# A change to a kernel

A Trainium2 kernel in Tile for eight cores. Each change is traced through the code before it is run; then its result is given, and at the end why.

## The inputs

From the reference program:

~~~python
D_MODEL = 1024
BATCH = 1
SEQ = 2048
DEPTH = 1
N_MEM = 256
MIX_WIDTH = D_MODEL
CONV_WIDTH = MIX_WIDTH // 2
CONV_GROUPS = 8
CONV_K = 3
GLA_HEADS = 4
GLA_DV = (MIX_WIDTH - CONV_WIDTH) // GLA_HEADS
GLA_DK = GLA_DV // 2
GLA_K_TOTAL = GLA_HEADS * GLA_DK
GLA_V_TOTAL = GLA_HEADS * GLA_DV
GLA_LOWRANK = 16
GLA_GATE_NORM = 16.0
GLA_CHUNK = 64
XA_HEADS = 4
XA_HEAD_DIM = D_MODEL // XA_HEADS
D_FF = 4 * D_MODEL
EPS = 1e-6
SPLITS = [CONV_WIDTH, CONV_WIDTH, CONV_WIDTH,
          GLA_K_TOTAL, GLA_K_TOTAL, GLA_V_TOTAL, GLA_V_TOTAL,
          GLA_LOWRANK, GLA_LOWRANK]
W_IN_COLS = int(sum(SPLITS))
kernel_name = "hybrid_conv_gla_memxattn_encoder_block"
_drawn_inputs = setup_float32
def setup_float32(seed: int = 0) -> dict:
    key = jax.random.key(0)
    ks = jax.random.split(key, 24)
    L, D = DEPTH, D_MODEL
    nrm = lambda k, shape, fan_in: jax.random.normal(k, shape, jnp.float32) * (fan_in ** -0.5)
    gain = lambda k, shape: 1.0 + 0.01 * jax.random.normal(k, shape, jnp.float32)
    bias = lambda k, shape: 0.1 * jax.random.normal(k, shape, jnp.float32)
    return {
        "x": jax.random.normal(ks[0], (BATCH, SEQ, D), jnp.float32),
        "mem": jax.random.normal(ks[1], (BATCH, N_MEM, D), jnp.float32),
        "mix_norm": gain(ks[2], (L, D)),
        "w_in": nrm(ks[3], (L, D, W_IN_COLS), D),
        "conv_w": nrm(ks[4], (L, CONV_K, CONV_WIDTH), CONV_K),
        "conv_norm": gain(ks[5], (L, CONV_WIDTH)),
        "w_af": nrm(ks[6], (L, GLA_LOWRANK, GLA_K_TOTAL), GLA_LOWRANK),
        "b_af": bias(ks[7], (L, GLA_K_TOTAL)),
        "w_ab": nrm(ks[8], (L, GLA_LOWRANK, GLA_K_TOTAL), GLA_LOWRANK),
        "b_ab": bias(ks[9], (L, GLA_K_TOTAL)),
        "gla_norm": gain(ks[10], (L, GLA_DV)),
        "w_out": nrm(ks[11], (L, MIX_WIDTH, D), MIX_WIDTH),
        "xa_norm": gain(ks[12], (L, D)),
        "mem_norm": gain(ks[13], (L, D)),
        "w_xq": nrm(ks[14], (L, D, D), D),
        "w_xkv": nrm(ks[15], (L, D, 2 * D), D),
        "w_xo": nrm(ks[16], (L, D, D), D),
        "mlp_norm": gain(ks[17], (L, D)),
        "w_up": nrm(ks[18], (L, D, D_FF), D),
        "w_down": nrm(ks[19], (L, D_FF, D), D_FF),
        "final_norm": gain(ks[20], (D,)),
    }
def setup_float32(seed=0):
    import zlib
    import numpy as np
    out = dict(_drawn_inputs(seed))
    spreads = {}
    factors = {'mix_norm': 4.293,
     'conv_norm': 8.0,
     'b_af': 5.133,
     'b_ab': 4.993,
     'gla_norm': 8.0,
     'xa_norm': 8.0,
     'mem_norm': 8.0,
     'mlp_norm': 7.247,
     'final_norm': 5.925}
    for name, (base, spread) in spreads.items():
        noise = np.random.default_rng([zlib.crc32(name.encode()), seed]).standard_normal(out[name].shape)
        drawn = base * np.exp(spread * noise) if base else spread * noise
        out[name] = __import__('jax').numpy.asarray(drawn.astype(out[name].dtype))
    for name, factor in factors.items():
        out[name] = (out[name] * factor).astype(out[name].dtype)
    return out
def setup_inputs():
    return {k: jnp.asarray(v).astype(jnp.bfloat16) for k, v in setup_float32(0).items()}
~~~

## The kernel

This version passes the check below.

~~~python
import numpy as np
import concourse.bass as bass
import concourse.tile as tile
from concourse import mybir
from concourse.libnrt import PhysicalAddress, get_dma_mask_from_physical, logical_to_physical_core_id
BF = mybir.dt.bfloat16
F32 = mybir.dt.float32
FH = mybir.dt.float16
AF = mybir.ActivationFunctionType
OP = mybir.AluOpType
AX = mybir.AxisListType
ET = mybir.EngineType
EPS = 1e-6
NENG = 8
GROUPS = [list(range(8))]
def input_shard_spec():
    return {}
def bcast(ap, n):
    return ap.unsqueeze(len(ap.shape)).to_broadcast(list(ap.shape) + [n])
def kernel(tc, ins, outs):
    nc = tc.nc
    V, S, G, PE = nc.vector, nc.scalar, nc.gpsimd, nc.tensor
    out = outs[0] if isinstance(outs, (list, tuple)) else outs
    pid = nc.partition_id()
    import ml_dtypes
    bf = ml_dtypes.bfloat16
    sidx = np.arange(128)[:, None]
    cidx = np.arange(128)[None, :]
    u16 = lambda a: np.ascontiguousarray(a).view(np.uint16)
    cst_np = np.concatenate([
        u16(np.eye(128, dtype=np.float16)), u16(np.eye(128, dtype=bf)), u16(np.ones((128, 128), dtype=bf)),
        u16(np.kron(np.eye(2), np.ones((64, 64))).astype(bf)),
        (sidx <= cidx).astype(np.uint16),
        u16(((sidx <= cidx) * 1.0 - (sidx < 64)).astype(np.float16)),
        u16(((sidx < cidx) * 1.0 - (sidx < 64)).astype(np.float16)),
        u16(np.concatenate([sidx < 64, sidx >= 64], axis=1).astype(np.float16))], axis=1)
    pm = np.zeros((8, 128, 36), np.float32)
    for r in range(8):
        for j in range(8):
            pm[r, :, 0 + j] = j < r
            pm[r, :, 8 + j] = j < r
            pm[r, :, 16 + j] = j > r
            pm[r, :, 24 + j] = j > r
        pm[r, 0, 32] = r > 0
        pm[r, 1, 32] = r < 7
    t_cst = nc.inline_tensor(cst_np, name="cstk")
    t_pm = nc.inline_tensor(pm, name="cpm")
    x = ins["x"][0]
    mem = ins["mem"][0]
    W = {k: ins[k][0].rearrange("(k p) n -> p k n", p=128)
         for k in ("w_in", "w_out", "w_xq", "w_xkv", "w_xo", "w_up", "w_down")}
    from contextlib import ExitStack
    with ExitStack() as es:
        cst = es.enter_context(tc.tile_pool(name="cst", bufs=1))
        wp = es.enter_context(tc.tile_pool(name="wp", bufs=8))
        big = es.enter_context(tc.tile_pool(name="big", bufs=1))
        wk = es.enter_context(tc.tile_pool(name="wk", bufs=2))
        ps = es.enter_context(tc.tile_pool(name="ps", bufs=8, space=bass.MemoryType.PSUM))
        es.enter_context(tc.manual_schedule(engines={ET.PE, ET.Activation, ET.DVE, ET.Pool, ET.SP}))
        def psum(shape, dt=F32, name="bank"):
            return ps.tile(shape, dt, tag="bank", name=name)
        xt = big.tile([128, 2, 1024], BF, tag="k4", bufs=8, name="xt")
        xh = big.tile([2, 1024], BF, name="xh")
        ck = cst.tile([128, 898], mybir.dt.uint16, name="ck")
        S.dma_start(out=ck[:], in_=t_cst[:])
        idh = ck[:, 0:128].bitcast(FH)
        ident, ones, blk1 = (ck[:, i * 128:i * 128 + 128].bitcast(BF) for i in (1, 2, 3))
        maskt = ck[:, 512:640]
        cum = [ck[:, 640 + dd * 128:768 + dd * 128].bitcast(FH) for dd in range(2)]
        halves = ck[:, 896:898].bitcast(FH)
        for b in range(2):
            nc.sync.dma_start(out=xt[:, b, :], in_=x[bass.ds(pid * 256 + b * 128, 128), :])
        xv = x.rearrange("(r t) d -> r t d", r=8)
        prow = cst.tile([8, 128], BF, name="prow")
        prow2 = cst.tile([24, 128], BF, name="prow2")
        prow3 = cst.tile([17, 128], BF, name="prow3")
        def rows(ap1d):
            return ap1d.rearrange("(k p) -> k p", p=128)
        S.dma_start(out=prow[0:8, :], in_=rows(ins["mix_norm"][0]))
        wab = cst.tile([33, 512], BF, name="wab")
        V.memset(wab[:], 0.0)
        epst = cst.tile([128, 1], F32, name="epst")
        V.memset(epst[:], EPS)
        lnst = cst.tile([128, 1], F32, name="lnst")
        V.memset(lnst[:], -float(np.log(16.0)))
        S.dma_start(out=wab[0:16, 0:256], in_=ins["w_af"][0])
        S.dma_start(out=wab[16:32, 256:512], in_=ins["w_ab"][0])
        S.preload_act_table_set("natural_log_exp_and_others")
        off = 0
        G.dma_start(out=wab[32:33, 0:256], in_=ins["b_af"][0:1, :])
        G.dma_start(out=wab[32:33, 256:512], in_=ins["b_ab"][0:1, :])
        pmt = cst.tile([128, 36], F32, name="pmt")
        for nm, n in (("mem_norm", 8), ("conv_w", 12), ("conv_norm", 4), ("gla_norm", 1), ("xa_norm", 8), ("mlp_norm", 8)):
            src = ins[nm][0]
            if nm == "conv_w":
                src = src.rearrange("j d -> (j d)")
            G.dma_start(out=prow2[off:off + n, :] if off < 24 else prow3[off - 24:off - 24 + n, :], in_=rows(src))
            off += n
            if nm == "conv_norm":
                G.dma_start(out=xh[0:1, :], in_=xv[bass.ds((pid + 7) % 8, 1), 255, :])
                G.dma_start(out=xh[1:2, :], in_=xv[bass.ds((pid + 1) % 8, 1), 0, :])
                G.dma_start(out=pmt[:], in_=t_pm[bass.ds(pid, 1), :, :].rearrange("a p f -> (a p) f"))
        def wchunk(key, k0, k1, c0, c1, eng=nc.sync):
            n = (k1 - k0) * (c1 - c0)
            t = wp.tile([128, n], BF, tag="w", name="w_" + key)
            v = t[:].rearrange("p (k n) -> p k n", k=k1 - k0)
            eng.dma_start(out=v, in_=W[key][:, k0:k1, c0:c1])
            return v
        wlr = cst.tile([128, 8, 32], BF, name="wlr")
        nc.sync.dma_start(out=wlr[:], in_=W["w_in"][:, :, 3072:3104])
        w_qk = wchunk("w_in", 0, 8, 1536, 2048)
        memt = big.tile([128, 2, 1024], BF, tag="k4", bufs=8, name="memt")
        nc.sync.dma_start(out=memt[:], in_=mem.rearrange("(b p) d -> p b d", p=128))
        w_v = wchunk("w_in", 0, 8, 2048, 2560)
        wkv = cst.tile([128, 8, 256], BF, name="wkv")
        nc.sync.dma_start(out=wkv[:, :, 0:128], in_=W["w_xkv"][:, :, bass.ds(pid * 128, 128)])
        nc.sync.dma_start(out=wkv[:, :, 128:256], in_=W["w_xkv"][:, :, bass.ds(pid * 128 + 1024, 128)])
        w_cu = wchunk("w_in", 0, 8, 1024, 1536)
        w_cc = wchunk("w_in", 0, 8, 512, 1024)
        w_cb = wchunk("w_in", 0, 8, 0, 512)
        cfk = cst.tile([128, 32], F32, name="cfk")
        V.memset(cfk[:], 1.0)
        V.memset(cfk[:, 0:32:8], 0.0)
        rallf = big.tile([128, 8, 264], F32, tag="k8a", name="rall")
        rall = rallf[:].bitcast(BF)
        kva = big.tile([128, 8, 512], FH, tag="k8b", name="kva")
        ex = ExitStack()
        cc = ex.enter_context(tc.collective(replica_groups=GROUPS, shared_outs=[rallf[:], kva[:]], sems=2))
        warm = cst.tile([128, 512], BF, name="warm")
        V.memset(warm[:], 0.0)
        pw = psum([128, 512])
        for i in range(13):
            PE.matmul(pw[:], lhsT=warm[:, 0:128], rhs=warm[:], start=True, stop=True)
        gf = cst.tile([128, 64], F32, name="gf")
        g_mix, g_mem, g_conv, g_gla = gf[:, 0:8], gf[:, 12:20], gf[:, 32:36], gf[:, 36:37]
        g_xa, g_mlp = gf[:, 37:45], gf[:, 45:53]
        def sumsq(xap, n, width, on_act):
            junk = wk.tile([128, 1024], BF, tag="w2k", name="junk", bufs=6)
            ss = wk.tile([128, 1], F32, tag="ss", name="ss", bufs=4)
            if on_act:
                S.activation(junk[:n, :width], xap, AF.Square, accum_out=ss[:n])
            else:
                V.scalar_tensor_tensor(junk[:n, :width], xap, 1.0, xap, OP.mult, OP.mult, accum_out=ss[:n])
            return ss
        def rstd(ss, n, width):
            S.activation(ss[:n], ss[:n], AF.Ln, scale=1.0 / width, bias=epst[:n])
            S.activation(ss[:n], ss[:n], AF.Exp, scale=-0.5)
        def trans_T(xs):
            pa_, pb_ = psum([128, 5, 128], FH), psum([128, 3, 128], FH)
            for k in range(8):
                PE.transpose(pa_[:, k, :] if k < 5 else pb_[:, k - 5, :], xs[:, k * 128:k * 128 + 128], idh)
            return pa_, pb_
        def evac_T(p, dst, g):
            V.tensor_tensor(dst[:, 0:5, :], p[0][:], bcast(g[:, 0:5], 128), OP.mult)
            for k in range(5, 8):
                S.activation(dst[:, k, :], p[1][:, k - 5, :], AF.Copy, scale=g[:, k:k + 1])
        hT = big.tile([128, 8, 258], FH, tag="k4", bufs=8, name="hT")
        ss0 = sumsq(xt[:, 0, :], 128, 1024, True)
        ss1 = sumsq(xt[:, 1, :], 128, 1024, False)
        rstd(ss0, 128, 1024)
        rstd(ss1, 128, 1024)
        xs_, px = [], []
        for b, ss in ((0, ss0), (1, ss1)):
            xs = wk.tile([128, 1024], FH, tag="w2k", name="xs", bufs=6)
            V.tensor_scalar(xs[:], xt[:, b, :], ss[:], None, OP.mult)
            px.append(trans_T(xs))
        p_g = psum([128, 8], BF)
        PE.transpose(p_g[:], prow[:], ident[0:8, 0:8])
        V.tensor_copy(gf[:, 0:8], p_g[:])
        for b in range(2):
            evac_T(px[b], hT[:, :, 1 + b * 128:129 + b * 128], g_mix)
        def proj(p_ap, w, c0, n, rhs, nk=8):
            for k in range(nk):
                PE.matmul(p_ap, lhsT=w[:, k, c0:c0 + n], rhs=rhs(k), start=(k == 0), stop=(k == nk - 1))
        own = lambda k: hT[:, k, 1:257]
        full = lambda k: hT[:, k, :]
        plr = psum([32, 256])
        proj(plr[:], wlr, 0, 32, own)
        lr = big.tile([33, 256], BF, name="lr")
        V.memset(lr[32:33, :], 1.0)
        S.copy(lr[0:32, :], plr[:])
        pk = psum([128, 2, 256])
        proj(pk[:, 0, :], w_qk, 256, 128, own)
        s16 = 1.0 / 16.0
        pz = [psum([128, 512]) for b in range(2)]
        for b in range(2):
            PE.matmul(pz[b][:], lhsT=lr[:, b * 128:b * 128 + 128], rhs=wab[:], start=True, stop=True)
        gw = big.tile([128, 8, 512], F32, tag="k16a", name="gw")
        la, mn = gw[:, 0:2, :], gw[:, 2:4, :]
        dgw = gw[:, 4:8, :].rearrange("p a b -> p (a b)").bitcast(FH).rearrange("p (j c) -> p j c", c=128)
        lah = big.tile([128, 2, 512], FH, name="lah")
        proj(pk[:, 1, :], w_qk, 384, 128, own)
        mss = [None, None]
        V.tensor_scalar(mn[:, 1, :], pz[1][:], 0.0, None, OP.min)
        S.activation(la[:, 0, :], pz[0][:], AF.Abs)
        V.tensor_scalar(mn[:, 0, :], pz[0][:], 0.0, None, OP.min)
        S.activation(la[:, 1, :], pz[1][:], AF.Abs)
        S.activation(la[:, 0, :], la[:, 0, :], AF.Exp, scale=-1.0)
        S.activation(la[:, 1, :], la[:, 1, :], AF.Exp, scale=-1.0)
        mss[0] = sumsq(memt[:, 0, :], 128, 1024, False)
        S.activation(la[:, 0, :], la[:, 0, :], AF.Ln, bias=1.0)
        S.activation(la[:, 1, :], la[:, 1, :], AF.Ln, bias=1.0)
        for b in range(2):
            V.tensor_tensor(lah[:, b, :], mn[:, b, :], la[:, b, :], OP.subtract)
        mss[1] = sumsq(memt[:, 1, :], 128, 1024, False)
        kT = big.tile([128, 2, 256], FH, name="kT")
        qT = big.tile([128, 2, 256], FH, name="qT")
        S.copy(kT[:], pk[:])
        pq = psum([128, 2, 256])
        for t in range(2):
            proj(pq[:, t, :], w_qk, t * 128, 128, own)
        vt = big.tile([128, 2, 512], FH, name="vt")
        pv_ = [psum([128, 512]) for b in range(2)]
        def vproj(b, k0, k1):
            for k in range(k0, k1):
                PE.matmul(pv_[b][:], lhsT=hT[:, k, 1 + b * 128:129 + b * 128], rhs=w_v[:, k, :], start=(k == 0), stop=(k == 7))
        vproj(0, 0, 4)
        ppc = [psum([128, 4, 128]) for dd in range(2)]
        phs = psum([128, 8, 2])
        for dd in range(2):
            for t in range(2):
                for b in range(2):
                    fs = slice(dd * 256 + t * 128, dd * 256 + t * 128 + 128)
                    PE.matmul(ppc[dd][:, t * 2 + b, :], lhsT=lah[:, b, fs], rhs=cum[dd], start=True, stop=True)
                    PE.matmul(phs[:, dd * 4 + t * 2 + b, :], lhsT=lah[:, b, fs], rhs=halves, start=True, stop=True)
        ek = big.tile([128, 4, 256], F32, tag="k4", bufs=8, name="ek")
        eq = big.tile([128, 4, 256], F32, tag="k4", bufs=8, name="eq")
        kd = big.tile([128, 4, 256], BF, name="kd")
        qd = big.tile([128, 4, 256], BF, name="qd")
        kd8 = kd[:].rearrange("p i (b t) -> p (i b) t", b=2)
        a12 = cst.tile([128, 8, 2], F32, name="a12")
        a1, a2 = a12[:, :, 0], a12[:, :, 1]
        dcy = cst.tile([128, 8], F32, name="dcy")
        hs_ = cst.tile([128, 8, 2], F32, name="hs_")
        def edir(dst, dd, sign):
            S.activation(dst[:, dd * 2:dd * 2 + 2, :].rearrange("p a b -> p (a b)"), ppc[dd][:].rearrange("p a b -> p (a b)"),
                         AF.Exp, scale=s16 * sign * (1 - 2 * dd))
        for dd in range(2):
            edir(ek, dd, -1)
            V.tensor_tensor(kd[:, dd * 2:dd * 2 + 2, :], kT[:], ek[:, dd * 2:dd * 2 + 2, :], OP.mult)
        S.copy(hs_[:], phs[:])
        S.activation(a12[:], hs_[:], AF.Exp, scale=s16)
        ssh = sumsq(xh[:], 2, 1024, True)
        rstd(mss[0], 128, 1024)
        rstd(mss[1], 128, 1024)
        rstd(ssh, 2, 1024)
        mxs = []
        for b in range(2):
            xs = wk.tile([128, 1024], FH, tag="w2k", name="xs", bufs=6)
            V.tensor_scalar(xs[:], memt[:, b, :], mss[b][:], None, OP.mult)
            mxs.append(xs)
        V.tensor_tensor(dcy[:], a1, a2, OP.mult)
        xhs = big.tile([2, 1024], FH, name="xhs")
        V.tensor_scalar(xhs[:], xh[:], ssh[:2], pmt[0:2, 32:33], OP.mult, OP.mult)
        vproj(0, 4, 8)
        vproj(1, 0, 8)
        kdt = big.tile([128, 8, 128], BF, name="kdt")
        pkt = [psum([128, 4, 128], BF) for dd in range(2)]
        for i in range(8):
            PE.transpose(pkt[i // 4][:, i % 4, :], kd8[:, i, :], ident)
        S.copy(vt[:, 0, :], pv_[0][:])
        S.copy(kdt[:, 4:8, :], pkt[1][:])
        S.copy(vt[:, 1, :], pv_[1][:])
        V.tensor_copy(kdt[:, 0:4, :], pkt[0][:])
        mT = big.tile([128, 8, 256], FH, tag="k4", bufs=8, name="mT")
        p_g = psum([128, 24], BF)
        PE.transpose(p_g[:], prow2[:], ident[0:24, 0:24])
        pm_ = [trans_T(mxs[0])]
        p_h = psum([128, 8, 2], FH)
        for k in range(8):
            PE.transpose(p_h[:, k, :], xhs[:, k * 128:k * 128 + 128], idh[0:2, 0:2])
        V.tensor_copy(gf[:, 12:36], p_g[:])
        V.tensor_tensor(hT[:, :, 0:258:257], p_h[:], bcast(g_mix, 2), OP.mult)
        S.activation(qT[:], pq[:], AF.Copy, scale=0.125)
        evac_T(pm_[0], mT[:, :, 0:128], g_mem)
        for dd in range(2):
            edir(eq, dd, 1)
            sl = slice(dd * 2, dd * 2 + 2)
            G.tensor_tensor(qd[:, sl, :], qT[:], eq[:, sl, :], OP.mult)
        U = big.tile([128, 8, 128], F32, tag="k4", bufs=8, name="U")
        payf = big.tile([128, 264], F32, name="pay")
        pay = payf[:, 0:256].bitcast(BF)
        logd = payf[:, 256:264]
        G.memset(logd[:, 4:8], 0.0)
        V.tensor_reduce(logd[:, 0:4], hs_[:].rearrange("p (i b) h -> p i (b h)", b=2), AX.X, OP.add)
        for dd in range(2):
            pu = psum([128, 4, 128])
            for j in range(4):
                i = dd * 4 + j
                t, b = j // 2, j % 2
                for e in range(2):
                    h = t * 2 + e
                    PE.matmul(pu[e * 64:e * 64 + 64, j, :], lhsT=kdt[:, i, e * 64:e * 64 + 64],
                              rhs=vt[:, b, h * 128:h * 128 + 128], start=True, stop=True)
            usc = a2 if dd == 0 else a1
            V.tensor_tensor(U[:, dd * 4:dd * 4 + 4, :], pu[:], bcast(usc[:, dd * 4:dd * 4 + 4], 128), OP.mult)
            for t in range(2):
                i0 = dd * 4 + t * 2
                near, far = (i0, i0 + 1) if dd == 0 else (i0 + 1, i0)
                o = (dd * 2 + t) * 128
                V.scalar_tensor_tensor(pay[:, o:o + 128], U[:, near, :], dcy[:, far:far + 1], U[:, far, :], OP.mult, OP.add)
        inc = cc.remote_dma_broadcast_einops(rallf[:], payf[:], remote_sem=cc.sems[0], repeat="R p f -> S p R f")
        cc.wait_inc(cc.sems[0], inc, acquire=[rallf[:]])
        w_g = wchunk("w_in", 0, 8, 2560, 3072, G)
        pm_.append(trans_T(mxs[1]))
        evac_T(pm_[1], mT[:, :, 128:256], g_mem)
        yT = big.tile([128, 8, 256], FH, tag="k4", bufs=8, name="yT")
        conv_yc = [None, None]
        def conv_mm(t):
            pcu = psum([128, 258])
            proj(pcu[:], w_cu, t * 128, 128, full)
            cu = wk.tile([128, 258], FH, tag="w1k", name="cu", bufs=8)
            S.copy(cu[:], pcu[:])
            pcc = psum([128, 258])
            proj(pcc[:], w_cc, t * 128, 128, full)
            hp = wk.tile([128, 258], F32, tag="w1k", name="hp", bufs=8)
            V.tensor_tensor(hp[:], pcc[:], cu[:], OP.mult)
            acc = wk.tile([128, 256], F32, tag="w1k", name="acc", bufs=8)
            V.tensor_scalar(acc[:], hp[:, 0:256], gf[:, 20 + t:21 + t], None, OP.mult)
            V.scalar_tensor_tensor(acc[:], hp[:, 1:257], gf[:, 24 + t:25 + t], acc[:], OP.mult, OP.add)
            V.scalar_tensor_tensor(acc[:], hp[:, 2:258], gf[:, 28 + t:29 + t], acc[:], OP.mult, OP.add)
            pcb = psum([128, 256])
            proj(pcb[:], w_cb, t * 128, 128, own)
            if t % 2 == 0:
                conv_yc[t // 2] = wk.tile([128, 2, 256], F32, tag="w2k", name="yc", bufs=6)
            V.tensor_tensor(conv_yc[t // 2][:, t % 2, :], pcb[:], acc[:], OP.mult)
        csq = [None, None]
        def conv_sq(h):
            yc = conv_yc[h]
            sq = wk.tile([128, 2, 256], BF, tag="w1k", name="sq", bufs=8)
            S.activation(sq[:], yc[:], AF.Square)
            csq[h] = sq
        def conv_norm(h):
            yc, sq = conv_yc[h], csq[h]
            pss = psum([128, 512])
            PE.matmul(pss[:], lhsT=blk1, rhs=sq[:].rearrange("p a b -> p (a b)"), start=True, stop=True)
            l = wk.tile([128, 2, 256], F32, tag="w2k", name="rl", bufs=6)
            lf = l[:].rearrange("p a b -> p (a b)")
            S.activation(lf, pss[:], AF.Ln, scale=1.0 / 64, bias=epst[:])
            S.activation(lf, lf, AF.Exp, scale=-0.5)
            for t2 in range(2):
                t = h * 2 + t2
                V.scalar_tensor_tensor(yT[:, t, :], yc[:, t2, :], g_conv[:, t:t + 1], l[:, t2, :], OP.mult, OP.mult)
        def mem_kv():
            kv = big.tile([128, 512], FH, name="kv")
            pkm = psum([128, 512])
            proj(pkm[:, 0:256], wkv, 0, 128, lambda k: mT[:, k, :])
            for b in range(2):
                for k in range(8):
                    PE.matmul(pkm[:, 256 + b * 128:384 + b * 128], lhsT=mT[:, k, b * 128:b * 128 + 128], rhs=wkv[:, k, 128:256],
                              start=(k == 0), stop=(k == 7))
            S.copy(kv[:], pkm[:])
            inc = cc.remote_dma_broadcast_einops(kva[:], kv[:], remote_sem=cc.sems[1], repeat="R p f -> S p R f")
            cc.wait_inc(cc.sems[1], inc, acquire=[kva[:]])
        sg = big.tile([128, 4, 256], FH, name="sg")
        def gate(h):
            pg = psum([128, 2, 256])
            for t2 in range(2):
                proj(pg[:, t2, :], w_g, (h * 2 + t2) * 128, 128, own)
            e_ = wk.tile([128, 2, 256], F32, tag="w2k", name="eg", bufs=6)
            S.activation(e_[:], pg[:], AF.Exp, scale=-1.0)
            S.activation(e_[:], e_[:], AF.Ln, bias=1.0)
            S.activation(e_[:], e_[:], AF.Exp, scale=-1.0)
            V.scalar_tensor_tensor(sg[:, h * 2:h * 2 + 2, :], pg[:], g_gla, e_[:], OP.mult, OP.mult)
        po = [None, None]
        def intra(e):
            sl = slice(e * 64, e * 64 + 64)
            pa = [psum([128, 2, 2, 128]) for dd in range(2)]
            for dd in (1, 0):
                for b in range(2):
                    for t in range(2):
                        PE.matmul(pa[dd][:, b, t, :], lhsT=kd8[sl, dd * 4 + t * 2 + b, :],
                                  rhs=qd[sl, dd * 2 + t, b * 128:b * 128 + 128], start=True, stop=True)
            at = wk.tile([128, 2, 2, 128], FH, tag="w1k", name="at", bufs=8)
            S.copy(at[:], pa[1][:])
            V.copy_predicated(at[:].rearrange("p b t c -> p (b t) c"), maskt.unsqueeze(1).to_broadcast([128, 4, 128]),
                              pa[0][:].rearrange("p b t c -> p (b t) c"))
            return at
        def intra_o(e, ats):
            po[e] = psum([128, 2, 2, 128], name=f"po{e}")
            for b in range(2):
                for t in range(2):
                    h = t * 2 + e
                    first = b == 0 and t == 0
                    PE.matmul(po[e][:, t, b, :], lhsT=vt[:, b, h * 128:h * 128 + 128], rhs=ats[:, b, t, :],
                              start=first, stop=False, skip_group_check=not first)
        Sst = big.tile([128, 4, 128], F32, name="Sst")
        Sb = big.tile([128, 8, 128], BF, name="Sb")
        wgt = cst.tile([128, 32], F32, name="wgt")
        def weights():
            lall = cst.tile([128, 32], F32, name="lall")
            incl = cst.tile([128, 32], F32, name="incl")
            ld = rallf[:, :, 256:260]
            lall3 = lall[:].rearrange("p (i j) -> p i j", j=8)
            incl3 = incl[:].rearrange("p (i j) -> p i j", j=8)
            pm3 = pmt[:, 0:32].rearrange("p (i j) -> p i j", j=8)
            V.tensor_tensor(lall3, ld.rearrange("p j i -> p i j"), pm3, OP.mult)
            V.tensor_tensor_scan(incl[:], cfk[:], lall[:], 0.0, OP.mult, OP.add)
            V.tensor_tensor(lall3[:, 0:2, :], incl3[:, 0:2, 7:8].to_broadcast([128, 2, 8]), incl3[:, 0:2, :], OP.subtract)
            V.tensor_tensor(lall3[:, 2:4, :], incl3[:, 2:4, :], lall3[:, 2:4, :], OP.subtract)
            S.activation(wgt[:], lall[:], AF.Exp, scale=s16)
            V.tensor_tensor(wgt[:], wgt[:], pmt[:, 0:32], OP.mult)
        def diags(i):
            for n, j in enumerate(range(0, 7) if i < 2 else range(1, 8)):
                V.tensor_scalar(dgw[:, i * 7 + n, :], idh, wgt[:, i * 8 + j:i * 8 + j + 1], None, OP.mult)
        pS = []
        def combine():
            p = psum([128, 4, 128])
            pS.append(p)
            for i in range(4):
                for n, j in enumerate(range(0, 7) if i < 2 else range(1, 8)):
                    PE.matmul(p[:, i, :], lhsT=dgw[:, i * 7 + n, :], rhs=rall[:, j, i * 128:i * 128 + 128],
                              start=(n == 0), stop=(n == 6))
        def states(i):
            dd = i // 2
            ssc = a1 if dd == 0 else a2
            n0, n1 = (i * 2, i * 2 + 1) if dd == 0 else (i * 2 + 1, i * 2)
            V.scalar_tensor_tensor(Sst[:, i, :], pS[0][:, i, :], dcy[:, n0:n0 + 1], U[:, n0, :], OP.mult, OP.add)
            S.activation(Sb[:, n0, :], pS[0][:, i, :], AF.Copy, scale=ssc[:, n0:n0 + 1])
            S.activation(Sb[:, n1, :], Sst[:, i, :], AF.Copy, scale=ssc[:, n1:n1 + 1])
        def inter(e):
            sl = slice(e * 64, e * 64 + 64)
            for b in range(2):
                for t in range(2):
                    for dd in range(2):
                        PE.matmul(po[e][:, t, b, :], lhsT=Sb[sl, dd * 4 + t * 2 + b, :],
                                  rhs=qd[sl, dd * 2 + t, b * 128:b * 128 + 128], start=False, stop=(dd == 1),
                                  skip_group_check=not (b == 0 and t == 0))
        def gla_sq(e):
            sq = wk.tile([128, 512], BF, tag="w1k", name="sq", bufs=8)
            S.activation(sq[:], po[e][:].rearrange("p t b c -> p (t b c)"), AF.Square)
            return sq
        def gla_out(e, sq):
            pof = po[e][:].rearrange("p t b c -> p (t b c)")
            pss = psum([128, 512])
            PE.matmul(pss[:], lhsT=ones, rhs=sq[:], start=True, stop=True)
            l = wk.tile([128, 512], F32, tag="w2k", name="rl", bufs=6)
            S.activation(l[:], pss[:], AF.Ln, scale=1.0 / 128, bias=epst[:])
            S.activation(l[:], l[:], AF.Exp, scale=-0.5)
            on = wk.tile([128, 2, 256], FH, tag="w1k", name="on", bufs=8)
            V.tensor_tensor(on[:].rearrange("p a b -> p (a b)"), pof, l[:], OP.mult)
            V.tensor_tensor(yT[:, 4 + e:8:2, :], on[:], sg[:, e:4:2, :], OP.mult)
        conv_mm(0)
        conv_mm(1)
        mem_kv()
        w_o = [wchunk("w_out", 0, 4, 0, 1024, G), wchunk("w_out", 4, 8, 0, 1024, G)]
        gfin = cst.tile([128, 1024], BF, name="gfin")
        G.dma_start(out=gfin[:], in_=ins["final_norm"][:].unsqueeze(0).to_broadcast([128, 1024]))
        w_q2 = [wchunk("w_xq", 0, 8, 512 * i, 512 * i + 512, G) for i in range(2)]
        w_xo = [wchunk("w_xo", 0, 8, 512 * i, 512 * i + 512, G) for i in range(2)]
        w_up = [wchunk("w_up", 0, 8, 512 * i, 512 * i + 512) for i in range(8)]
        w_dn = [wchunk("w_down", 4 * i, 4 * i + 4, 0, 1024) for i in range(8)]
        conv_sq(0)
        weights()
        conv_mm(2)
        p_g = psum([128, 18], BF)
        PE.transpose(p_g[:, 0:17], prow3[:], ident[0:17, 0:17])
        V.tensor_copy(gf[:, 36:53], p_g[:, 0:17])
        conv_norm(0)
        diags(0)
        diags(1)
        conv_mm(3)
        at0 = intra(0)
        diags(2)
        diags(3)
        conv_sq(1)
        gate(0)
        combine()
        for i in range(4):
            states(i)
        conv_norm(1)
        intra_o(0, at0)
        at1 = intra(1)
        gate(1)
        intra_o(1, at1)
        xx = big.tile([128, 16, 256], F32, tag="k16b", name="xx")
        x1, x2 = xx[:, 0:8, :], xx[:, 8:16, :]
        h2 = big.tile([128, 8, 256], BF, tag="k4", bufs=8, name="h2")
        sq1 = big.tile([128, 8, 256], BF, tag="k4", bufs=8, name="sq1")
        pwo = {}
        def wout_part(b, h, ks, first=False, last=False):
            bs = slice(b * 128, b * 128 + 128)
            if first:
                pwo[b, h] = psum([128, 4, 128], name=f"pwo{b}{h}")
            p = pwo[b, h]
            for m in range(4):
                mm = h * 4 + m
                if first:
                    PE.matmul(p[:, m, :], lhsT=xt[:, b, mm * 128:mm * 128 + 128], rhs=ident, start=(m == 0), stop=False,
                              skip_group_check=m > 0)
                for k in ks:
                    PE.matmul(p[:, m, :], lhsT=w_o[k // 4][:, k % 4, mm * 128:mm * 128 + 128], rhs=yT[:, k, bs],
                              start=False, stop=last and k == ks[-1], skip_group_check=m > 0)
        inter(0)
        sq_a = gla_sq(0)
        inter(1)
        sq_b = gla_sq(1)
        wout_part(0, 0, range(4), first=True)
        gla_out(0, sq_a)
        wout_part(0, 1, range(4), first=True)
        gla_out(1, sq_b)
        wout_part(1, 0, range(4), first=True)
        wout_part(1, 1, range(4), first=True)
        for b in range(2):
            for h in range(2):
                wout_part(b, h, (4, 6))
        for b in range(2):
            bs = slice(b * 128, b * 128 + 128)
            for h in range(2):
                wout_part(b, h, (5, 7), last=True)
                p = pwo[b, h]
                hs = slice(h * 4, h * 4 + 4)
                V.tensor_tensor(h2[:, hs, bs], p[:], bcast(g_xa[:, hs], 128), OP.mult)
                S.activation(sq1[:, hs, bs], p[:], AF.Square)
                S.copy(x1[:, hs, bs], p[:])
        x2b = big.tile([128, 8, 256], BF, tag="k4", bufs=8, name="x2b")
        h3 = big.tile([128, 8, 256], BF, tag="k4", bufs=8, name="h3")
        sq2 = big.tile([128, 8, 256], BF, tag="k4", bufs=8, name="sq2")
        oT = big.tile([128, 8, 256], BF, tag="k4", bufs=8, name="oT")
        q2 = big.tile([128, 8, 256], BF, tag="k4", bufs=8, name="q2")
        x2t = big.tile([128, 2, 1024], BF, tag="k4", bufs=8, name="x2t")
        r2 = cst.tile([128, 2], F32, name="r2")
        rq, pr, mx, sm, psc, ppt, prT = {}, {}, {}, {}, {}, {}, {}
        half = lambda b: slice(b * 128, b * 128 + 128)
        def xq(b, h):
            p = psum([128, 4, 128])
            for m in range(4):
                proj(p[:, m, :], w_q2[h], m * 128, 128, lambda k: h2[:, k, half(b)])
            S.copy(q2[:, h * 4:h * 4 + 4, half(b)], p[:])
        def stat(b):
            pst = psum([128, 2])
            for k in range(8):
                PE.matmul(pst[:, 0:1], lhsT=sq1[:, k, half(b)], rhs=ones[:, 0:1], start=(k == 0), stop=(k == 7))
            rq[b] = wk.tile([128, 2], F32, tag="rq", name="rq")
            S.activation(rq[b][:, 1:2], pst[:, 0:1], AF.Ln, scale=1.0 / 1024, bias=epst[:])
            S.activation(rq[b][:, 0:1], rq[b][:, 1:2], AF.Exp, scale=-0.5, bias=lnst[:])
            V.tensor_scalar(rq[b][:, 1:2], rq[b][:, 0:1], -1.0, None, OP.mult)
        def scores(b, h2_, soft=True):
            if h2_ == 0:
                pr[b] = wk.tile([128, 4, 256], BF, tag="w2k", name="pr", bufs=6)
                mx[b] = wk.tile([128, 4], F32, tag="mx", name="mx")
                sm[b] = wk.tile([128, 4], F32, tag="sm", name="sm")
            p = psum([128, 2, 256])
            psc[b, h2_] = p
            for e in range(2):
                h = h2_ * 2 + e
                for t in range(2):
                    PE.matmul(p[:, e, :], lhsT=q2[:, h * 2 + t, half(b)], rhs=kva[:, h * 2 + t, 0:256], start=(t == 0), stop=(t == 1))
            if soft:
                softmax(b, h2_)
        def softmax(b, h2_):
            p = psc[b, h2_]
            hs = slice(h2_ * 2, h2_ * 2 + 2)
            V.tensor_reduce(mx[b][:, hs], p[:], AX.X, OP.max)
            V.tensor_scalar(mx[b][:, hs], mx[b][:, hs], rq[b][:, 1:2], None, OP.mult)
            for e in range(2):
                h = h2_ * 2 + e
                S.activation(pr[b][:, h, :], p[:, e, :], AF.Exp, bias=mx[b][:, h:h + 1], scale=rq[b][:, 0:1], accum_out=sm[b][:, h:h + 1])
        def softnorm(b):
            V.reciprocal(sm[b][:], sm[b][:])
            for h in range(4):
                V.tensor_scalar(pr[b][:, h, :], pr[b][:, h, :], sm[b][:, h:h + 1], None, OP.mult)
        def pT(b):
            ppt = [psum([128, 4, 128], BF) for i in range(2)]
            prT[b] = wk.tile([128, 8, 128], BF, tag="w2k", name="prT", bufs=6)
            for h in range(4):
                for mt in range(2):
                    PE.transpose(ppt[h // 2][:, (h % 2) * 2 + mt, :], pr[b][:, h, mt * 128:mt * 128 + 128], ident)
            for i in range(2):
                V.tensor_copy(prT[b][:, i * 4:i * 4 + 4, :], ppt[i][:])
        def pv(b):
            for hh in range(2):
                p = psum([128, 4, 128])
                for m in range(4):
                    j = hh * 4 + m
                    for mt in range(2):
                        PE.matmul(p[:, m, :], lhsT=kva[:, j, 256 + mt * 128:384 + mt * 128], rhs=prT[b][:, (j // 2) * 2 + mt, :],
                                  start=(mt == 0), stop=(mt == 1))
                if hh == 0:
                    S.copy(oT[:, hh * 4:hh * 4 + 4, half(b)], p[:])
                else:
                    V.tensor_copy(oT[:, hh * 4:hh * 4 + 4, half(b)], p[:])
        def xo(b, h):
            p = psum([128, 4, 128])
            for m in range(4):
                proj(p[:, m, :], w_xo[h], m * 128, 128, lambda k: oT[:, k, half(b)])
            hs, bs = slice(h * 4, h * 4 + 4), half(b)
            V.tensor_tensor(x2[:, hs, bs], p[:], x1[:, hs, bs], OP.add)
            V.tensor_tensor(h3[:, hs, bs], x2[:, hs, bs], bcast(g_mlp[:, hs], 128), OP.mult)
            S.copy(x2b[:, hs, bs], x2[:, hs, bs])
            S.activation(sq2[:, hs, bs], x2[:, hs, bs], AF.Square)
        actt = [big.tile([128, 16, 256], BF, tag="k8" + "ab"[i], name=f"act{i}") for i in range(2)]
        def relu2(p, dst):
            ru = wk.tile([128, 512], BF, tag="w1k", name="ru", bufs=8)
            S.activation(ru[:], p[:].rearrange("p a b -> p (a b)"), AF.Relu)
            r3 = ru[:].rearrange("p (a b) -> p a b", a=p.shape[1])
            V.tensor_tensor(dst, r3, r3, OP.mult)
        upp = {}
        def up_half(c, b, m0, m1):
            if m0 == 0:
                upp[c, b] = psum([128, 4, 128], name="upp")
            p = upp[c, b]
            for m in range(m0, m1):
                proj(p[:, m, :], w_up[c], m * 128, 128, lambda k: h3[:, k, half(b)])
            if m1 == 4:
                relu2(p, actt[0][:, c * 4:c * 4 + 4, half(b)])
        xq(0, 0)
        stat(0)
        xq(0, 1)
        xq(1, 0)
        scores(0, 0)
        scores(0, 1)
        softnorm(0)
        xq(1, 1)
        scores(1, 0, False)
        pT(0)
        scores(1, 1, False)
        pv(0)
        stat(1)
        softmax(1, 0)
        xo(0, 0)
        softmax(1, 1)
        softnorm(1)
        xo(0, 1)
        pT(1)
        up_half(0, 0, 0, 2)
        pv(1)
        up_half(0, 0, 2, 4)
        xo(1, 0)
        xo(1, 1)
        up_half(1, 0, 0, 4)
        up_half(0, 1, 0, 4)
        up_half(1, 1, 0, 4)
        for c in range(2, 8):
            for mp in range(2):
                p = psum([128, 2, 256])
                for m in range(2):
                    proj(p[:, m, :], w_up[c], (mp * 2 + m) * 128, 128, lambda k: h3[:, k, :])
                j = c * 4 + mp * 2
                relu2(p, actt[j // 16][:, j % 16:j % 16 + 2, :])
            if c == 2:
                for b in range(2):
                    pst = psum([128, 2])
                    for k in range(8):
                        PE.matmul(pst[:, 0:1], lhsT=sq2[:, k, half(b)], rhs=ones[:, 0:1], start=(k == 0), stop=(k == 7))
                    V.tensor_scalar(r2[:, b:b + 1], pst[:, 0:1], 1.0 / 1024, EPS, OP.mult, OP.add)
                    pt = psum([128, 8, 128], BF)
                    for k in range(8):
                        PE.transpose(pt[:, k, :], x2b[:, k, half(b)], ident)
                    S.copy(x2t[:, b, :], pt[:].rearrange("p a b -> p (a b)"))
                V.reciprocal(r2[:], r2[:])
        ex.close()
        fin = big.tile([128, 2, 1024], BF, tag="k4", bufs=8, name="fin")
        gat = [big.tile([128, 8, 1024], BF, tag="k16" + "ab"[b], name=f"gat{b}") for b in range(2)]
        ov = out[0].rearrange("(r b p) d -> b p r d", r=8, b=2)
        cc = es.enter_context(tc.collective(replica_groups=GROUPS, shared_outs=[gat[0][:], gat[1][:]], sems=3))
        def gather(b, parts):
            for arm in tc.SwitchCoreId([ET.Pool, ET.SP], n=512):
                me = arm.logical % 8
                dst = logical_to_physical_core_id(arm.logical % 128 - me, arm.node_id_4, trn_type="TRN2")
                pa = PhysicalAddress.from_phys(dst)
                free = get_dma_mask_from_physical(arm.pa.phys, dst)
                eng = [e for e in range(16) if free >> e & 1][:NENG]
                for c0, c1, sem in parts:
                    cc.remote_dma(gat[b][:, me, c0:c1], fin[:, b, c0:c1], remote_sem=cc.sems[sem], pid=pa.pnc,
                                  routing_id=pa.rid, dma_engine_mask=sum(1 << e for e in eng))
                if me == 0:
                    for c0, c1, sem in parts:
                        cc.wait_inc(cc.sems[sem], 8 * NENG, acquire=[gat[b][:, :, c0:c1]])
                        nc.sync.dma_start(out=ov[b][:, :, c0:c1], in_=gat[b][:, :, c0:c1])
        for b in range(2):
            y = [wk.tile([128, 512], F32, tag="w2k", name=f"y{h}", bufs=6) for h in range(2)]
            ss = wk.tile([128, 2], F32, tag="fss", name="fss")
            for h in range(2):
                cs = slice(h * 512, h * 512 + 512)
                p = psum([128, 512])
                for k in range(32):
                    PE.matmul(p[:], lhsT=actt[k // 16][:, k % 16, half(b)], rhs=w_dn[k // 4][:, k % 4, cs], start=(k == 0), stop=(k == 31))
                V.scalar_tensor_tensor(y[h][:], p[:], r2[:, b:b + 1], x2t[:, b, cs], OP.mult, OP.add)
                jk = wk.tile([128, 512], BF, tag="w1k", name="jk", bufs=8)
                S.activation(jk[:], y[h][:], AF.Square, accum_out=ss[:, h:h + 1])
                if h == 0:
                    V.tensor_tensor(y[0][:], y[0][:], gfin[:, cs], OP.mult)
                    V.tensor_scalar(ss[:, 0:1], ss[:, 0:1], 1.0 / 1024, EPS, OP.mult, OP.add)
            rf = wk.tile([128, 1], F32, tag="rf", name="rf")
            S.activation(rf[:], ss[:, 1:2], AF.Ln, scale=1.0 / 1024, bias=ss[:, 0:1])
            S.activation(rf[:], rf[:], AF.Exp, scale=-0.5)
            S.activation(fin[:, b, 0:512], y[0][:], AF.Copy, scale=rf[:])
            V.scalar_tensor_tensor(fin[:, b, 512:1024], y[1][:], rf[:], gfin[:, 512:1024], OP.mult, OP.mult)
            gather(b, [(0, 1024, 0)] if b == 0 else [(0, 512, 1), (512, 1024, 2)])
~~~

## The check

Each version is built for the chip and then run in the instruction-level simulator with its race detector on. The run must end, and the outputs must be finite and agree with the reference within bounds. A version can fail by a data race, a semaphore race, a deadlock, NaN or inf, wrong values, a read of memory that it has not written, or a refusal by the build. The simulator fills memory that was never written with NaN and refuses most reads of bytes that still belong to an earlier tile. Tile gives a tile its slot at its first write; tiles of one tag take their slots in the order in which the code first writes them, while other ready work may be reordered; a deadlock over slots is found when the kernel is built.

## Change 1, to the kernel above

~~~diff
--- before.py
+++ after.py
@@ -129,8 +129,10 @@
         warm = cst.tile([128, 512], BF, name="warm")
         V.memset(warm[:], 0.0)
         pw = psum([128, 512])
-        for i in range(13):
-            PE.matmul(pw[:], lhsT=warm[:, 0:128], rhs=warm[:], start=True, stop=True)
+        def warm_up(n):
+            for i in range(n):
+                PE.matmul(pw[:], lhsT=warm[:, 0:128], rhs=warm[:], start=True, stop=True)
+        warm_up(9)
         gf = cst.tile([128, 64], F32, name="gf")
         g_mix, g_mem, g_conv, g_gla = gf[:, 0:8], gf[:, 12:20], gf[:, 32:36], gf[:, 36:37]
         g_xa, g_mlp = gf[:, 37:45], gf[:, 45:53]
@@ -157,6 +159,10 @@
         hT = big.tile([128, 8, 258], FH, tag="k4", bufs=8, name="hT")
         ss0 = sumsq(xt[:, 0, :], 128, 1024, True)
         ss1 = sumsq(xt[:, 1, :], 128, 1024, False)
+        p_g = psum([128, 8], BF)
+        PE.transpose(p_g[:], prow[:], ident[0:8, 0:8])
+        V.tensor_copy(gf[:, 0:8], p_g[:])
+        warm_up(5)
         rstd(ss0, 128, 1024)
         rstd(ss1, 128, 1024)
         xs_, px = [], []
@@ -164,9 +170,7 @@
             xs = wk.tile([128, 1024], FH, tag="w2k", name="xs", bufs=6)
             V.tensor_scalar(xs[:], xt[:, b, :], ss[:], None, OP.mult)
             px.append(trans_T(xs))
-        p_g = psum([128, 8], BF)
-        PE.transpose(p_g[:], prow[:], ident[0:8, 0:8])
-        V.tensor_copy(gf[:, 0:8], p_g[:])
+        warm_up(5)
         for b in range(2):
             evac_T(px[b], hT[:, :, 1 + b * 128:129 + b * 128], g_mix)
         def proj(p_ap, w, c0, n, rhs, nk=8):
@@ -306,19 +310,28 @@
         evac_T(pm_[1], mT[:, :, 128:256], g_mem)
         yT = big.tile([128, 8, 256], FH, tag="k4", bufs=8, name="yT")
         conv_yc = [None, None]
-        def conv_mm(t):
+        def conv_mm(t, fill=()):
+            fill = iter(fill)
+            def step(n=3):
+                for _, f in zip(range(n), fill):
+                    f()
             pcu = psum([128, 258])
             proj(pcu[:], w_cu, t * 128, 128, full)
             cu = wk.tile([128, 258], FH, tag="w1k", name="cu", bufs=8)
             S.copy(cu[:], pcu[:])
             pcc = psum([128, 258])
             proj(pcc[:], w_cc, t * 128, 128, full)
+            step()
             hp = wk.tile([128, 258], F32, tag="w1k", name="hp", bufs=8)
             V.tensor_tensor(hp[:], pcc[:], cu[:], OP.mult)
+            step()
             acc = wk.tile([128, 256], F32, tag="w1k", name="acc", bufs=8)
             V.tensor_scalar(acc[:], hp[:, 0:256], gf[:, 20 + t:21 + t], None, OP.mult)
+            step()
             V.scalar_tensor_tensor(acc[:], hp[:, 1:257], gf[:, 24 + t:25 + t], acc[:], OP.mult, OP.add)
+            step()
             V.scalar_tensor_tensor(acc[:], hp[:, 2:258], gf[:, 28 + t:29 + t], acc[:], OP.mult, OP.add)
+            step(99)
             pcb = psum([128, 256])
             proj(pcb[:], w_cb, t * 128, 128, own)
             if t % 2 == 0:
@@ -401,8 +414,9 @@
             S.activation(wgt[:], lall[:], AF.Exp, scale=s16)
             V.tensor_tensor(wgt[:], wgt[:], pmt[:, 0:32], OP.mult)
         def diags(i):
-            for n, j in enumerate(range(0, 7) if i < 2 else range(1, 8)):
+            def one(n, j):
                 V.tensor_scalar(dgw[:, i * 7 + n, :], idh, wgt[:, i * 8 + j:i * 8 + j + 1], None, OP.mult)
+            return [lambda n=n, j=j: one(n, j) for n, j in enumerate(range(0, 7) if i < 2 else range(1, 8))]
         pS = []
         def combine():
             p = psum([128, 4, 128])
@@ -452,26 +466,22 @@
         w_dn = [wchunk("w_down", 4 * i, 4 * i + 4, 0, 1024) for i in range(8)]
         conv_sq(0)
         weights()
-        conv_mm(2)
+        conv_mm(2, diags(0) + diags(1))
         p_g = psum([128, 18], BF)
         PE.transpose(p_g[:, 0:17], prow3[:], ident[0:17, 0:17])
         V.tensor_copy(gf[:, 36:53], p_g[:, 0:17])
         conv_norm(0)
-        diags(0)
-        diags(1)
-        conv_mm(3)
+        conv_mm(3, diags(2) + diags(3))
         at0 = intra(0)
-        diags(2)
-        diags(3)
         conv_sq(1)
         gate(0)
         combine()
         for i in range(4):
             states(i)
+        at1 = intra(1)
+        gate(1)
         conv_norm(1)
         intra_o(0, at0)
-        at1 = intra(1)
-        gate(1)
         intra_o(1, at1)
         xx = big.tile([128, 16, 256], F32, tag="k16b", name="xx")
         x1, x2 = xx[:, 0:8, :], xx[:, 8:16, :]
@@ -613,20 +623,20 @@
         softnorm(0)
         xq(1, 1)
         scores(1, 0, False)
+        stat(1)
         pT(0)
         scores(1, 1, False)
+        softmax(1, 0)
+        softmax(1, 1)
         pv(0)
-        stat(1)
-        softmax(1, 0)
+        softnorm(1)
         xo(0, 0)
-        softmax(1, 1)
-        softnorm(1)
+        pT(1)
         xo(0, 1)
-        pT(1)
+        pv(1)
         up_half(0, 0, 0, 2)
-        pv(1)
+        xo(1, 0)
         up_half(0, 0, 2, 4)
-        xo(1, 0)
         xo(1, 1)
         up_half(1, 0, 0, 4)
         up_half(0, 1, 0, 4)
@@ -653,7 +663,7 @@
         fin = big.tile([128, 2, 1024], BF, tag="k4", bufs=8, name="fin")
         gat = [big.tile([128, 8, 1024], BF, tag="k16" + "ab"[b], name=f"gat{b}") for b in range(2)]
         ov = out[0].rearrange("(r b p) d -> b p r d", r=8, b=2)
-        cc = es.enter_context(tc.collective(replica_groups=GROUPS, shared_outs=[gat[0][:], gat[1][:]], sems=3))
+        cc = es.enter_context(tc.collective(replica_groups=GROUPS, shared_outs=[gat[0][:], gat[1][:]], sems=5))
         def gather(b, parts):
             for arm in tc.SwitchCoreId([ET.Pool, ET.SP], n=512):
                 me = arm.logical % 8
@@ -669,22 +679,34 @@
                         cc.wait_inc(cc.sems[sem], 8 * NENG, acquire=[gat[b][:, :, c0:c1]])
                         nc.sync.dma_start(out=ov[b][:, :, c0:c1], in_=gat[b][:, :, c0:c1])
         for b in range(2):
+            cols = [(0, 512), (512, 1024)] if b == 0 else [(0, 512), (512, 768), (768, 1024)]
             y = [wk.tile([128, 512], F32, tag="w2k", name=f"y{h}", bufs=6) for h in range(2)]
-            ss = wk.tile([128, 2], F32, tag="fss", name="fss")
-            for h in range(2):
-                cs = slice(h * 512, h * 512 + 512)
-                p = psum([128, 512])
+            yv = [y[c0 // 512][:, c0 % 512:c0 % 512 + c1 - c0] for c0, c1 in cols]
+            ss = wk.tile([128, 3], F32, tag="fss", name="fss")
+            last = len(cols) - 1
+            for h, (c0, c1) in enumerate(cols):
+                p = psum([128, c1 - c0])
                 for k in range(32):
-                    PE.matmul(p[:], lhsT=actt[k // 16][:, k % 16, half(b)], rhs=w_dn[k // 4][:, k % 4, cs], start=(k == 0), stop=(k == 31))
-                V.scalar_tensor_tensor(y[h][:], p[:], r2[:, b:b + 1], x2t[:, b, cs], OP.mult, OP.add)
+                    PE.matmul(p[:], lhsT=actt[k // 16][:, k % 16, half(b)], rhs=w_dn[k // 4][:, k % 4, c0:c1], start=(k == 0), stop=(k == 31))
+                V.scalar_tensor_tensor(yv[h], p[:], r2[:, b:b + 1], x2t[:, b, c0:c1], OP.mult, OP.add)
                 jk = wk.tile([128, 512], BF, tag="w1k", name="jk", bufs=8)
-                S.activation(jk[:], y[h][:], AF.Square, accum_out=ss[:, h:h + 1])
-                if h == 0:
-                    V.tensor_tensor(y[0][:], y[0][:], gfin[:, cs], OP.mult)
+                S.activation(jk[:, 0:c1 - c0], yv[h], AF.Square, accum_out=ss[:, h:h + 1])
+                if h < last:
+                    V.tensor_tensor(yv[h], yv[h], gfin[:, c0:c1], OP.mult)
+                    if h > 0:
+                        V.tensor_tensor(ss[:, 0:1], ss[:, 0:1], ss[:, h:h + 1], OP.add)
+                if h == last - 1:
                     V.tensor_scalar(ss[:, 0:1], ss[:, 0:1], 1.0 / 1024, EPS, OP.mult, OP.add)
             rf = wk.tile([128, 1], F32, tag="rf", name="rf")
-            S.activation(rf[:], ss[:, 1:2], AF.Ln, scale=1.0 / 1024, bias=ss[:, 0:1])
+            S.activation(rf[:], ss[:, last:last + 1], AF.Ln, scale=1.0 / 1024, bias=ss[:, 0:1])
             S.activation(rf[:], rf[:], AF.Exp, scale=-0.5)
-            S.activation(fin[:, b, 0:512], y[0][:], AF.Copy, scale=rf[:])
-            V.scalar_tensor_tensor(fin[:, b, 512:1024], y[1][:], rf[:], gfin[:, 512:1024], OP.mult, OP.mult)
-            gather(b, [(0, 1024, 0)] if b == 0 else [(0, 512, 1), (512, 1024, 2)])
+            if b == 0:
+                S.activation(fin[:, b, 0:512], y[0][:], AF.Copy, scale=rf[:])
+                V.scalar_tensor_tensor(fin[:, b, 512:1024], y[1][:], rf[:], gfin[:, 512:1024], OP.mult, OP.mult)
+                gather(b, [(0, 1024, 0)])
+            else:
+                S.activation(fin[:, b, 0:256], y[0][:, 0:256], AF.Copy, scale=rf[:])
+                V.tensor_scalar(fin[:, b, 256:512], y[0][:, 256:512], rf[:], None, OP.mult)
+                S.activation(fin[:, b, 512:768], y[1][:, 0:256], AF.Copy, scale=rf[:])
+                V.scalar_tensor_tensor(fin[:, b, 768:1024], y[1][:, 256:512], rf[:], gfin[:, 768:1024], OP.mult, OP.mult)
+                gather(b, [(i * 256, i * 256 + 256, 1 + i) for i in range(4)])
~~~

### Trace

1. The diff, hunk by hunk.
 - `warm_up(n)` replaces the 13-trip loop. It is called with 9, 5 and 5, always on the PSUM tile `pw`, reading `warm`.
 - The `p_g` transpose and the copy to `gf[:, 0:8]` move ahead of `rstd` and the `trans_T` calls (tag "bank").
 - `conv_mm(t, fill=())` gains `step`, which runs callables between its Vector instructions.
 - `diags(i)` returns closures instead of emitting. They are handed to `conv_mm(2)` and `conv_mm(3)` and write `dgw` from `wgt`.
 - `intra(1)` and `gate(1)` move ahead of `conv_norm(1)` and `intra_o(0)` (tags w1k, w2k, bank).
 - Attention order changes: `stat(1)`, `softmax(1, *)`, `softnorm(1)`, `pT(1)`, `pv(1)` and `xo(1, 0)` shift.
 - `sems=3` becomes 5.
 - The output loop takes `cols`, three pieces for b = 1; `ss` becomes [128,3]; `gather(1)` has four parts.

2. Warm-up and banks. Eight slots serve tag "bank". First writes now run pw, p_g, then pa, pb, pa, pb, then plr and pk: eight tiles. The ninth, `pz[0]`, needs a freed slot. `pw` has no reader and its last access is the second `warm_up(5)`, before `plr` in PE order; `p_g` is freed by its Vector copy. Could PE wait on a slot that only a later PE instruction frees? No: everything freeing these two slots precedes `pz` in code. `warm` is filled by `V.memset(warm[:], 0.0)` before the first matmul, and each warm matmul has `start=True`, so nothing stale accumulates.

3. The moved `p_g`. It reads `prow`, written by `S.dma_start(out=prow[0:8, :]...)`, and `ident` inside `ck`, whose load is issued above it. The [128,8] BF output from an 8-row input is unchanged. Vector now waits for this transpose after `ss1` and before `xs`. The transpose needs only the two loads and the preceding warm matmuls, none of which waits for Vector work placed after the copy. `g_mix` is still written before `evac_T`. The later rebinding of the name `p_g` to 24-row and 18-column tiles harms no earlier use. Closed.

4. `step` and its counts. `zip(range(n), fill)` asks `range` first, so when the range ends no callable is taken and lost. For `conv_mm(2)`, `diags(0) + diags(1)` has 7 + 7 = 14 entries: steps take 0–2, 3–5, 6–8, 9–11, then `step(99)` takes 12 and 13. All 14 run. `conv_mm(3)` does the same with `diags(2) + diags(3)`. The default `fill=()` gives an empty iterator for calls 0 and 1.

5. Closure binding. Is `i` late-bound across calls? `one` closes over the `i` of its own `diags` call, and `n=n, j=j` fix the rest. Block `i * 7 + n` runs from 0 to 27; `dgw` holds 4·512·2/128 = 32 blocks, and `combine` reads the same indices. `la` and `mn` occupy `gw[:, 0:4, :]`, disjoint from `dgw`. `wgt` is finished by `weights()`, which precedes `conv_mm(2)`. Vector already executed `weights()` before `conv_mm(2)`, so the diagonals add no new foreign wait; the one Scalar exponential they depend on precedes the convolution's Scalar copy. Inside the accumulation, `acc` is touched by three ordered Vector instructions, and the inserted ones write only `dgw`. No cycle.

6. The `intra(1)`/`gate(1)` move. w1k first writes after `conv_mm(3)` are at0, sq, at1, sq_a, as before, since `conv_norm` allocates none there. In w2k the order becomes yc0, yc1, rl0, eg0, eg1, rl1: six tiles for `bufs=6`, with yc0 and rl0 finished at `conv_norm(0)`. The junk and xs tiles ahead of them are consumed earlier in code. Banks live together: pS, two `pa`, pg, pss, po0, po1, seven at most, and pS and `pa` are read before the later ones. `g_gla` is `gf[:, 36:37]`, copied after `conv_mm(2)`, before either gate. `qd` and `kd8` are old. `at0` survives until `intra_o(0)` because its slot is not freed before that read. PE, Scalar and Vector all see combine/states, intra, gate, norm in one order, so no data wait points forward.

7. Attention. `stat(1)` reads `sq1` half 1, written by the output projection; it writes `rq[1]` before `softmax(1, 0)`. `pr[1]`, `mx[1]` and `sm[1]` are created in `scores(1, 0, False)`. `softmax(1, 1)` follows `scores(1, 1, False)`. `softnorm(1)` comes before `pT(1)`, which comes before `pv(1)`, then `xo(1, 0)`. Could `up_half(0, 0, 0, 2)` read an unwritten `h3`? It needs half 0 of all eight k, and both `xo(0, 0)` and `xo(0, 1)` precede it.

8. Slots there. w2k first writes remain pr0, prT0, pr1, prT1, because `pT(0)` still precedes `softmax(1, 0)`. From `scores(1, 0)` to `scores(1, 1)` the live banks are sc10, the stat bank, two ppt and sc11: five. `upp` of (0,0) is open while `xo(1, 0)` uses another tile; two live tiles hold different banks, so neither group's start clears the other's written bits (the Trainium skill, "PSUM — Partial Sum Buffer": a first matmul clears its bank over the quadrants it writes). k4 first writes stay q2, oT, then h3, x2b, sq2. `actt[0]` starts after `combine` is long done with `rall`; `actt[1]` starts at c = 4, after `pv(1)`'s last read of `kva`.

9. Output arithmetic, b = 0: last = 1. h = 0 multiplies y0 by gain and scales `ss[:, 0:1]`, as h == last − 1; h = 1 leaves y1 plain. `rf` reads `ss[:, 1:2]`. Same values as before.

10. b = 1: last = 2. h = 0 covers 0–512, gained. h = 1 covers y1[:, 0:256], gained, adds ss1 into ss0, then scales and adds EPS. h = 2 covers y1[:, 256:512], plain, and fills ss2. The result is (ss0+ss1)/1024 + EPS + ss2/1024: right, EPS once. Is gain applied twice or missed? `fin` 0–512 and 512–768 only multiply by `rf`; 768–1024 uses `gfin[:, 768:1024]`. Each column gets it once. The Square of `yv[h]` is coded before the in-place gain, so Tile orders the write after the read.

11. Operands. `p` of 256 fp32 columns is inside one bank; `w_dn` chunks have 1024 columns. `jk[:, 0:256]` is never read. The per-partition `rf` column in `V.tensor_scalar` is a legal [P,1] scalar. `ss` grows by 4 bytes before padding; space is unaffected.

12. Gather. Parts are (i·256, i·256+256, 1+i): semaphores 1 to 4, inside `sems=5`, with 0 kept by b = 0. Each semaphore gets one transfer from each of eight cores with eight engines, and the wait is `8 * NENG` = 64, as for the earlier parts. No two parts share a semaphore, which heeds the Trainium skill page "DMA: Bandwidth & Descriptors" on two in-flight transfers filling one count. The four column ranges are disjoint and cover 1024; each store reads only what its wait acquired. All four ranges of `fin[:, 1, :]` are written before the call. Runs of 512 bytes are legal. Any cap of the builder on collective semaphores is not in the printed lines; five is small beside 256.

13. Weighing: no fault was met. The riskiest new access is the fourfold gather, closed by `[(i * 256, i * 256 + 256, 1 + i) for i in range(4)]` against `sems=5`. Next is the gain over three column pieces, closed by step 10. The forecast is a pass.

Verdict before the run: it passes the check (chance of passing: 90 in 100).

### Result

The version passed the check.

## Why change 1 passed

A near version read memory that it had not written, or went out of bounds:

~~~text
concourse.bass_interp.WorkerFailure: Worker process crashed during simulation: 1 (exit code 1), 2 (exit code 1), 3 (exit code 1), 4 (exit code 1), 5 (exit code 1), 6 (exit code 1), 7 (exit code 1), 8 (exit code 1)
Worker 1 raised RuntimeError: Attempt to read data for sbuf tensor gw_268 (id: 37) accessed memory that's uninitialized
(The other workers' errors are in this exception's `raised`, and on stderr.)
~~~

From that version to this one:

~~~diff
--- before.py
+++ after.py
@@ -314,5 +314,5 @@
             fill = iter(fill)
             def step(n=3):
-                for f, _ in zip(fill, range(n)):
+                for _, f in zip(range(n), fill):
                     f()
             pcu = psum([128, 258])
~~~

The riskiest place is the `step` iterator inside `conv_mm`, which now emits every `dgw` diagonal that `combine` reads. Each `diags` list has 7 entries, so `conv_mm(2)` and `conv_mm(3)` receive 14 closures each. `for _, f in zip(range(n), fill):` asks `range(n)` first. When the range is exhausted, `zip` stops before touching `fill`, so the steps run 3, 3, 3, 3 and 2: all 14, and all 28 blocks are written.

The near version had `zip(fill, range(n))`. There, each of the first three `step()` calls draws a fourth closure, finds the range empty and drops it; the fourth call runs out of closures first. The order is 0–2 run, 3 dropped; 4–6, 7 dropped; 8–10, 11 dropped; 12–13 run, after which `fill` is empty. Three diagonals are lost per `conv_mm` call: with n the index within a list, i=0 loses n=3, i=1 loses n=0 and n=4 (and likewise i=2, i=3).

`combine` still reads `dgw[:, i * 7 + n, :]` for all n, and `dgw` is a view of `gw`. The message names `gw_268` as uninitialized, which fits exactly; the particular block is not in the message. The deciding rule is Python's argument order in `zip`, visible in the code. The earlier loop wrote each block directly and had no iterator to lose from.

On a chip. No chip run of this version is shown, and a pass in the simulator leaves that open.

The trace in hindsight. Step 4 decided it: "when the range ends no callable is taken and lost", with 14 of 14 counted, and step 5 matched the indices to `combine`.

Step 6's slot orders recount as given: yc1 is first written in `conv_mm(2)`, ahead of rl0 in `conv_norm(0)`, and no other w1k tile comes between at0, sq, at1 and sq_a.

Step 12's "each of eight cores with eight engines" agrees with `8 * NENG`. Step 3 has one slip: it calls a later `p_g` a 24-row tile, where `psum([128, 24], BF)` has 24 columns; nothing turns on it. 

Step 12 left open a builder cap on collective semaphores; the pass shows five are accepted.

To carry over. When instruction emission is moved into closures drained in portions by `zip`, check which argument is advanced first and count the closures run against the blocks later read.
